# Tail of the MLA section: ordering of the last pair's value matmuls within the first output-projection block

A Trainium2 kernel in raw Bass, reviewed for correctness before it was run.

## The reference

~~~python
import math
import jax, jax.numpy as jnp
from jax import lax
import numpy as np
D_MODEL = 2048
BATCH = 1
SEQ = 256
DEPTH = 2
N_A = DEPTH // 2
N_B = DEPTH - N_A
DA_HEADS = 8
DA_HEAD_DIM = 128
DA_ROT = DA_HEAD_DIM // 4
DA_QKV = 3 * DA_HEADS * 2 * DA_HEAD_DIM
MLA_HEADS = 16
Q_LORA = 384
KV_LORA = 512
QK_NOPE = 128
QK_ROPE = 64
V_DIM = 128
D_FF = 4 * D_MODEL
ROPE_THETA = 500000.0
Q_BLOCK = 128
NORM_EPS = 1e-6
SUBLN_EPS = 1e-5
kernel_name = "yoco_diffattn_mla_hybrid"
def rms_norm(x, g, eps=NORM_EPS):
    xf = x.astype(jnp.float32)
    y = xf * lax.rsqrt(jnp.mean(xf * xf, axis=-1, keepdims=True) + eps)
    return (y * g.astype(jnp.float32)).astype(x.dtype)
def rope_cos_sin(positions, rot_dim, dtype):
    inv = ROPE_THETA ** (-jnp.arange(0, rot_dim, 2, dtype=jnp.float32) / rot_dim)
    ang = positions.astype(jnp.float32)[..., None] * inv
    return jnp.cos(ang).astype(dtype), jnp.sin(ang).astype(dtype)
def apply_rope(x, cos, sin):
    x1, x2 = jnp.split(x, 2, axis=-1)
    return jnp.concatenate([x1 * cos - x2 * sin, x2 * cos + x1 * sin], axis=-1)
def partial_rope(x, cos, sin, rot):
    return jnp.concatenate([apply_rope(x[..., :rot], cos, sin), x[..., rot:]], axis=-1)
def to_blocks(t):
    B, S = t.shape[:2]
    return jnp.moveaxis(t.reshape((B, S // Q_BLOCK, Q_BLOCK) + t.shape[2:]), 1, 0)
def from_blocks(t):
    t = jnp.moveaxis(t, 0, 1)
    return t.reshape((t.shape[0], t.shape[1] * t.shape[2]) + t.shape[3:])
def causal_softmax(s, blk_idx, seq):
    q_pos = blk_idx * Q_BLOCK + jnp.arange(Q_BLOCK)
    mask = jnp.arange(seq)[None, :] <= q_pos[:, None]
    return jax.nn.softmax(jnp.where(mask, s, -jnp.inf), axis=-1)
def diff_attention_core(q1, q2, k1, k2, v, lam):
    S = q1.shape[1]
    scale = DA_HEAD_DIM ** -0.5
    def block(args):
        qa, qb, i = args
        s1 = jnp.einsum('bqhd,bkhd->bhqk', qa, k1, preferred_element_type=jnp.float32) * scale
        s2 = jnp.einsum('bqhd,bkhd->bhqk', qb, k2, preferred_element_type=jnp.float32) * scale
        a = causal_softmax(s1, i, S) - lam * causal_softmax(s2, i, S)
        return jnp.einsum('bhqk,bkhe->bqhe', a.astype(v.dtype), v)
    out = lax.map(block, (to_blocks(q1), to_blocks(q2), jnp.arange(S // Q_BLOCK)))
    return from_blocks(out)
def diff_attention(h, w_qkv, lam_vecs, subln_g, w_o, cos, sin, layer_idx):
    B, S, _ = h.shape
    n_qk = DA_HEADS * 2 * DA_HEAD_DIM
    q, k, v = jnp.split(h @ w_qkv, [n_qk, 2 * n_qk], axis=-1)
    c, s_ = cos[:, :, None, :], sin[:, :, None, :]
    q = partial_rope(q.reshape(B, S, 2 * DA_HEADS, DA_HEAD_DIM), c, s_, DA_ROT)
    k = partial_rope(k.reshape(B, S, 2 * DA_HEADS, DA_HEAD_DIM), c, s_, DA_ROT)
    q = q.reshape(B, S, DA_HEADS, 2, DA_HEAD_DIM)
    k = k.reshape(B, S, DA_HEADS, 2, DA_HEAD_DIM)
    v = v.reshape(B, S, DA_HEADS, 2 * DA_HEAD_DIM)
    lam_init = 0.8 - 0.6 * math.exp(-0.3 * layer_idx)
    lv = lam_vecs.astype(jnp.float32)
    lam = jnp.exp(jnp.sum(lv[0] * lv[1])) - jnp.exp(jnp.sum(lv[2] * lv[3])) + lam_init
    o = diff_attention_core(q[..., 0, :], q[..., 1, :], k[..., 0, :], k[..., 1, :], v, lam)
    o = rms_norm(o, subln_g, eps=SUBLN_EPS) * (1.0 - lam_init)
    return o.reshape(B, S, DA_HEADS * 2 * DA_HEAD_DIM) @ w_o
def shared_latent_kv(x, kv_in_norm_g, w_dkv, kv_norm_g, w_ukv, cos, sin):
    B, S, _ = x.shape
    kv_a = rms_norm(x, kv_in_norm_g) @ w_dkv
    c_kv = rms_norm(kv_a[..., :KV_LORA], kv_norm_g)
    k_rope = apply_rope(kv_a[..., KV_LORA:], cos, sin)
    kv = (c_kv @ w_ukv).reshape(B, S, MLA_HEADS, QK_NOPE + V_DIM)
    return kv[..., :QK_NOPE], k_rope, kv[..., QK_NOPE:]
def mla_core(q_nope, q_rope, k_nope, k_rope, v):
    S = q_nope.shape[1]
    scale = (QK_NOPE + QK_ROPE) ** -0.5
    def block(args):
        qn, qr, i = args
        s = (jnp.einsum('bqhd,bkhd->bhqk', qn, k_nope, preferred_element_type=jnp.float32)
             + jnp.einsum('bqhr,bkr->bhqk', qr, k_rope, preferred_element_type=jnp.float32)) * scale
        p = causal_softmax(s, i, S)
        return jnp.einsum('bhqk,bkhd->bqhd', p.astype(v.dtype), v)
    out = lax.map(block, (to_blocks(q_nope), to_blocks(q_rope), jnp.arange(S // Q_BLOCK)))
    return from_blocks(out)
def mla_attention(h, w_dq, q_norm_g, w_uq, w_o, k_nope, k_rope, v, cos, sin):
    B, S, _ = h.shape
    cq = rms_norm(h @ w_dq, q_norm_g)
    q = (cq @ w_uq).reshape(B, S, MLA_HEADS, QK_NOPE + QK_ROPE)
    q_rope = apply_rope(q[..., QK_NOPE:], cos[:, :, None, :], sin[:, :, None, :])
    o = mla_core(q[..., :QK_NOPE], q_rope, k_nope, k_rope, v)
    return o.reshape(B, S, MLA_HEADS * V_DIM) @ w_o
def sq_relu_mlp(h, w_up, w_down):
    return jnp.square(jax.nn.relu(h @ w_up)) @ w_down
def setup_inputs(seed: int = 0) -> dict:
    key = jax.random.key(seed)
    ks = jax.random.split(key, 24)
    f32 = jnp.float32
    def w(k, shape, fan_in):
        return jax.random.normal(k, shape, f32) * (fan_in ** -0.5)
    def gain(k, shape):
        return 1.0 + 0.02 * jax.random.normal(k, shape, f32)
    return {
        "x": jax.random.normal(ks[0], (BATCH, SEQ, D_MODEL), f32),
        "positions": jnp.broadcast_to(jnp.arange(SEQ, dtype=jnp.int32), (BATCH, SEQ)),
        "a_norm_g": gain(ks[1], (N_A, D_MODEL)),
        "a_w_qkv": w(ks[2], (N_A, D_MODEL, DA_QKV), D_MODEL),
        "a_lambda": 0.1 * jax.random.normal(ks[3], (N_A, 4, DA_HEAD_DIM), f32),
        "a_subln_g": gain(ks[4], (N_A, 2 * DA_HEAD_DIM)),
        "a_w_o": w(ks[5], (N_A, DA_HEADS * 2 * DA_HEAD_DIM, D_MODEL), DA_HEADS * 2 * DA_HEAD_DIM),
        "kv_in_norm_g": gain(ks[6], (D_MODEL,)),
        "w_dkv": w(ks[7], (D_MODEL, KV_LORA + QK_ROPE), D_MODEL),
        "kv_norm_g": gain(ks[8], (KV_LORA,)),
        "w_ukv": w(ks[9], (KV_LORA, MLA_HEADS * (QK_NOPE + V_DIM)), KV_LORA),
        "b_norm_g": gain(ks[10], (N_B, D_MODEL)),
        "b_w_dq": w(ks[11], (N_B, D_MODEL, Q_LORA), D_MODEL),
        "b_q_norm_g": gain(ks[12], (N_B, Q_LORA)),
        "b_w_uq": w(ks[13], (N_B, Q_LORA, MLA_HEADS * (QK_NOPE + QK_ROPE)), Q_LORA),
        "b_w_o": w(ks[14], (N_B, MLA_HEADS * V_DIM, D_MODEL), MLA_HEADS * V_DIM),
        "mlp_norm_g": gain(ks[15], (DEPTH, D_MODEL)),
        "w_up": w(ks[16], (DEPTH, D_MODEL, D_FF), D_MODEL),
        "w_down": w(ks[17], (DEPTH, D_FF, D_MODEL), D_FF),
        "final_norm_g": gain(ks[18], (D_MODEL,)),
    }
def reference(x, positions, a_norm_g, a_w_qkv, a_lambda, a_subln_g, a_w_o,
              kv_in_norm_g, w_dkv, kv_norm_g, w_ukv,
              b_norm_g, b_w_dq, b_q_norm_g, b_w_uq, b_w_o,
              mlp_norm_g, w_up, w_down, final_norm_g):
    cos_a, sin_a = rope_cos_sin(positions, DA_ROT, x.dtype)
    cos_b, sin_b = rope_cos_sin(positions, QK_ROPE, x.dtype)
    k_nope = k_rope = v = None
    for l in range(DEPTH):
        if l < N_A:
            x = x + diff_attention(rms_norm(x, a_norm_g[l]), a_w_qkv[l], a_lambda[l],
                                   a_subln_g[l], a_w_o[l], cos_a, sin_a, l)
        else:
            j = l - N_A
            if j == 0:
                k_nope, k_rope, v = shared_latent_kv(x, kv_in_norm_g, w_dkv, kv_norm_g,
                                                     w_ukv, cos_b, sin_b)
            x = x + mla_attention(rms_norm(x, b_norm_g[j]), b_w_dq[j], b_q_norm_g[j],
                                  b_w_uq[j], b_w_o[j], k_nope, k_rope, v, cos_b, sin_b)
        x = x + sq_relu_mlp(rms_norm(x, mlp_norm_g[l]), w_up[l], w_down[l])
    return rms_norm(x, final_norm_g)
_drawn_inputs = setup_inputs
def setup_inputs(seed=0):
    import zlib
    import numpy as np
    out = dict(_drawn_inputs(seed))
    spreads = {}
    factors = {'a_subln_g': 4.101,
     'kv_in_norm_g': 8.0,
     'kv_norm_g': 8.0,
     'b_norm_g': 8.0,
     'b_q_norm_g': 8.0,
     'mlp_norm_g': 2.714,
     'final_norm_g': 2.868}
    for name, (base, spread) in spreads.items():
        noise = np.random.default_rng([zlib.crc32(name.encode()), seed]).standard_normal(out[name].shape)
        drawn = base * np.exp(spread * noise) if base else spread * noise
        out[name] = __import__('jax').numpy.asarray(drawn.astype(out[name].dtype))
    for name, factor in factors.items():
        out[name] = (out[name] * factor).astype(out[name].dtype)
    return out
~~~

## The kernel before

This version failed with a data race:

~~~text
PsumBankConflict: PSUM bank conflict (core 0): PE WRITE(side1) and the earlier DVE READ(side1) both use PSUM bank 5, partitions 0-31, and nothing orders them: the earlier instruction is DVE instruction #983 and engine PE is only synchronized with DVE instructions through #982. Two engines may not access one 2048-byte PSUM bank within the same 32-partition quadrant at the same time, reads included and whether or not their bytes overlap (here partitions 0-127 on DVE and 0-127 on PE): the bank is one single-ported RAM per partition and the hardware does not arbitrate. On trn2 the NEFF runs to completion and NRT reports TRAINIUM_NC_ERROR_TYPE_PSUM_COLLISION (NRT_EXEC_COMPLETED_WITH_ERR, code 1004), a colliding read can return corrupted data and a colliding Activation or DVE write is mostly dropped; measured for every pairing of a PE write, an Activation read or write and a DVE read or write in one block, clean across quadrants and across banks. Order the two with a semaphore wait, or put them on different banks. (neuron-cc's scheduler fences such pairs, in a pass concourse does not run; Tile serializes the accesses to each PSUM bank.)
Prior Instruction I-11019 : DVE TensorTensor wait:S[opB_hi]>=23 out=[dt.float32r@opB_set+6400:[[8192, 128], [512, 2], [1, 256]]] in=[dt.float32@side1_set:[[512, 128], [1, 512]], dt.float32@opB_set+6144:[[8192, 128], [512, 2], [1, 256]]] op=AluOpType.subtract  update:S[opB_lo]++1
[cut]
~~~

Parts that the change does not touch are left out, as marked.

~~~python
from contextlib import ExitStack
import concourse.bass as bass
import numpy as np
from concourse import mybir
F32 = mybir.dt.float32
F32R = mybir.dt.float32r
I32 = mybir.dt.int32
ALU = mybir.AluOpType
ACT = mybir.ActivationFunctionType
AX = mybir.AxisListType
P = 128
SEQ, D = 256, 2048
TT = SEQ // P
KC = D // P
NB = 512
DFF = 4 * D
DA_HEADS, DA_DIM, DA_ROT = 8, 128, 32
MLA_HEADS, Q_LORA, KV_LORA, NOPE, ROPE, VDIM = 16, 384, 512, 128, 64, 128
THETA = 500000.0
EPS, SUB_EPS = 1e-6, 1e-5
LAM_INIT = 0.2
DA_SCALE = float(DA_DIM) ** -0.5
MLA_SCALE = float(NOPE + ROPE) ** -0.5
MASKED = -3.0e38
KEYS = P + 2 * P
DA_PAIRS = DA_HEADS // 2
QUARTERS = DFF // D
JB = D // NB
MLA_PAIRS = MLA_HEADS // 2
B_QKV = 0
B_WO = B_QKV + 3 * DA_PAIRS
B_MLP = [B_WO + JB, 0]
B_DKV = B_MLP[0] + 2 * JB * QUARTERS
B_RQ = B_DKV + 1
B_MLA = B_RQ + 1
B_BWO = B_MLA + MLA_PAIRS // 2
B_MLP[1] = B_BWO + JB
B_END = B_MLP[1] + 2 * JB * QUARTERS
U_WO = (2 * DA_PAIRS, DA_PAIRS)
U_MLP = [(U_WO[0] + 2, U_WO[1] + 2), None]
U_DKV = (U_MLP[0][0] + 16, U_MLP[0][1] + 16)
U_MLA = (U_DKV[0] + 1, U_DKV[1] + 1)
U_BWO = (U_MLA[0] + MLA_PAIRS, U_MLA[1] + MLA_PAIRS)
U_MLP[1] = (U_BWO[0] + 2, U_BWO[1] + 2)
G_A, G_MLP, G_KVIN, G_B, G_KV, G_Q, G_SUB, G_END = 0, (16, 32), 48, 64, 80, 84, 87, 89
V_INIT, V_WO, V_MLP0, V_BWO, V_MLP1 = 0, 4, 8, 12, 16
TWO_PI = 2 * np.pi
# ... lines 48 to 55 left out
def rope_frequencies():
    a = np.float32(THETA) ** (-np.arange(0, DA_ROT, 2, dtype=np.float32) / np.float32(DA_ROT))
    b = np.float32(THETA) ** (-np.arange(0, ROPE, 2, dtype=np.float32) / np.float32(ROPE))
    return np.tile(np.concatenate([a, b]).astype(np.float32)[None], (P, 1))
def trunk(nc, x, positions, a_norm_g, a_w_qkv, a_lambda, a_subln_g, a_w_o, kv_in_norm_g, w_dkv, kv_norm_g,
# ... lines 61 to 64 left out
    W_QKV, W_O, W_BO = chunked(a_w_qkv[0]), chunked(a_w_o[0]), chunked(b_w_o[0])
    W_UP = [chunked(w_up[l]) for l in range(2)]
    W_DOWN = [chunked(w_down[l]) for l in range(2)]
    W_DKV, W_DQ, W_UKV, W_UQ = chunked(w_dkv), chunked(b_w_dq[0]), chunked(w_ukv), chunked(b_w_uq[0])
    x_tok = x[0].rearrange("(t p) n -> p t n", p=P)
    out_tok = out[0].rearrange("(t p) n -> p t n", p=P)
    with ExitStack() as ctx:
        def sb(name, shape, dt=F32):
            return ctx.enter_context(nc.sbuf_tensor(name, shape, dt))
        def psum(name, shape):
            return ctx.enter_context(nc.psum_tensor(name, shape, F32))
        def sem(name):
            return ctx.enter_context(nc.semaphore(name))
# ... lines 78 to 181 left out
        opB_hi = sem("opB_hi")
        opB_lo = sem("opB_lo")
        relu_done = sem("relu_done")
        hid_hi = sem("hid_hi")
# ... lines 186 to 197 left out
        def _(sp):
# ... lines 199 to 214 left out
            qkv(0, True)
            with sp.Fori(1, DA_PAIRS) as p:
                qkv(p, False)
            with sp.Fori(0, JB) as j:
# ... lines 219 to 243 left out
        def _(pool):
# ... lines 245 to 260 left out
            stream_scale(0)
            with pool.Fori(0, DA_PAIRS) as p:
                sub_norm(p)
            stream_scale(2)
# ... lines 265 to 269 left out
        def _(pe):
# ... lines 271 to 328 left out
                            done = tr(bank[:, SEQ * cc + P * t:SEQ * cc + P * t + P], xs[:, t, col:col + P], ident[:])
                    done.then_inc(xT_done, 1)
            pe.wait_ge(const_ready, 4)
            pe.wait_ge(gains_in, 16 * 8)
            tr(side[3][:, 0:G_END], gain_rows, ident[0:G_END, 0:G_END]).then_inc(gains_t, 1)
            pe.wait_ge(gains_ready, 2)
            def transpose_x_in(v):
                pe.wait_ge(x_in[v], 16)
                transpose_x(V_INIT + v)
            transpose_x_in(0)
            def transpose_qk(i, b0):
                pe.wait_ge(roped, i + 1)
                for hh in range(4):
                    for t in range(TT):
                        done = tr(side[b0 + hh // 2][:, SEQ * (hh % 2) + P * t:SEQ * (hh % 2) + P * t + P],
                                  stage[:, t, P * hh:P * hh + P], ident[:])
                done.then_inc(qkT_done, 1)
            def da_scores(p):
                pe.wait_ge(qkT_ready, 4 * p + 4)
                for m in range(4):
                    mm(side[m][:, 0:P], qT[:, m, 0:P], kT[:, m, 0:P], start=True, stop=True)
                    mm(side[m][:, P:KEYS], qT[:, m, P:SEQ], kT[:, m, :], start=True,
                       stop=True).then_inc(scores_done, 1)
            def transpose_attn(heads_before, b0, masks):
                pe.wait_ge(masked, masks)
                for h in range(2):
                    pe.wait_ge(attn_ready, 2 * heads_before + 2 * h + 2)
                    for k in range(3):
                        done = tr(side[b0 + h][:, P * k:P * k + P], attn[:, h, P * k:P * k + P], ident[:])
                    done.then_inc(attnT_done, 1)
            def da_values(p, v_drained, banks_read=None):
                pe.wait_ge(drained[0], v_drained)
                if banks_read is not None:
                    pe.wait_ge(qkT_ready, banks_read)
                for h in range(2):
                    pe.wait_ge(attnT_ready, 2 * p + h + 1)
                    cols = slice(2 * DA_DIM * h, 2 * DA_DIM * (h + 1))
                    mm(side[h][:, 0:SEQ], attnT[:, h, 0:P], kv_sb[:, 0, 0, cols], start=True, stop=True)
                    mm(side[h][:, SEQ:NB], attnT[:, h, P:2 * P], kv_sb[:, 0, 0, cols], start=True, stop=False)
                    mm(side[h][:, SEQ:NB], attnT[:, h, 2 * P:KEYS], kv_sb[:, 0, 1, cols], start=False,
                       stop=True).then_inc(pv_done, 1)
            def transpose_o(p):
                pe.wait_ge(o_ready, p + 1)
                for h in range(2):
                    for e in range(2):
                        for t in range(TT):
                            done = tr(side[h][:, SEQ * e + P * t:SEQ * e + P * t + P], o_sb[:, h, t, P * e:P * e + P],
                                      ident[:])
                    done.then_inc(oT_done, 1)
            def opA_ready(first):
                return lambda hf: pe.wait_ge(xT_lo, 4 * (first + hf // 2) + 4)
            def qkv(p, first):
                b = B_QKV + 3 * p
                prev = None if first else p - 1
                if first:
                    block_tok(b, 0, 0, opA, ready=opA_ready(V_INIT), aside={
                        0: lambda: transpose_x_in(1), 2: lambda: transpose_x_in(2), 4: lambda: transpose_x_in(3)})
                else:
                    block_tok(b, 0, 2 * p, opA, aside={0: lambda: da_scores(prev)})
                block_tok(b + 1, 1, p, opA, aside={2: lambda: transpose_qk(2 * p, 0)} if first else {
                    1: lambda: transpose_attn(2 * prev, 2, 4 * prev + 4),
                    2: lambda: transpose_qk(2 * p, 0),
                    4: lambda: da_values(prev, 4 * prev + 4, 4 * prev + 6)})
                aside = {3: lambda: transpose_qk(2 * p + 1, 2)}
                if not first:
                    aside[1] = lambda: transpose_o(prev)
                block_tok(b + 2, 0, 2 * p + 1, opA, aside=aside)
            qkv(0, True)
            with pe.Fori(1, DA_PAIRS) as p:
                qkv(p, False)
            last = DA_PAIRS - 1
            block_tok(B_WO, 1, U_WO[1], opB, ready=lambda hf: pe.wait_ge(opB_lo, 2 * hf + 2), aside={
                0: lambda: da_scores(last),
                3: lambda: transpose_attn(2 * last, 2, 4 * last + 4),
                4: lambda: da_values(last, 4 * last + 4),
                5: lambda: transpose_o(last)})
            def out_proj(b0, uses, v0):
                for j in range(1, JB):
                    s, ps = (j + 1) % 2, j % 2
                    block_tok(b0 + j, s, uses[s] + j // 2, opB, aside={
                        1: lambda: transpose_x(v0 + j - 1, ps, uses[ps] + (j - 1) // 2 + 1)})
            out_proj(B_WO, U_WO, V_WO)
            def mlp(l, v_in, v_out):
                u = U_MLP[l]
                def up(q):
                    with pe.Fori(0, JB // 2) as i:
                        for k in range(2):
                            block_feat(B_MLP[l] + 2 * JB * q + 2 * i + k, 1 - k, u[1 - k] + JB * q + i)
                def hidden_ready(q):
                    return lambda hf: pe.wait_ge(hid_lo, 2 * JB * (QUARTERS * l + q) + hf + 1)
                for j in range(JB):
                    s = (j + 1) % 2
                    block_feat(B_MLP[l] + j, s, u[s] + j // 2, ready=None if j else opA_ready(v_in), aside={} if j else {
                        1: lambda: transpose_x(v_in + JB - 1, 0, u[0])})
                with pe.Fori(0, QUARTERS - 1) as q:
                    with pe.Fori(0, JB // 2) as i:
                        for k in range(2):
                            block_tok(B_MLP[l] + 2 * JB * q + JB + 2 * i + k, 1 - k, u[1 - k] + JB * q + 2 + i, opB,
                                      ready=hidden_ready(q))
                    up(q + 1)
                q = QUARTERS - 1
                for j in range(JB):
                    s, ps = (j + 1) % 2, j % 2
                    aside = {}
                    if v_out is not None and j:
                        aside[1] = lambda: transpose_x(v_out + j - 1, ps, u[ps] + JB * q + 2 + (j - 1) // 2 + 1)
                    block_tok(B_MLP[l] + 2 * JB * q + JB + j, s, u[s] + JB * q + 2 + j // 2, opB,
                              ready=hidden_ready(q), aside=aside)
            mlp(0, V_WO, V_MLP0)
            def transpose_ckv():
                pe.wait_ge(drained[1], 2 * (U_DKV[1] + 1))
                pe.wait_ge(xT_lo, 4 * (V_MLP0 + JB))
                for k in range(2):
                    for cc in range(2):
                        for t in range(TT):
                            col = P * (2 * k + cc)
                            done = tr(side[k][:, SEQ * cc + P * t:SEQ * cc + P * t + P], stage[:, t, col:col + P], ident[:])
                    done.then_inc(latT_done, 1)
            block_tok(B_DKV, 1, U_DKV[1], opA, ready=opA_ready(V_MLP0), aside={
                1: lambda: transpose_x(V_MLP0 + JB - 1, 0, U_DKV[0])})
            block_tok(B_RQ, 0, U_DKV[0], opA, n=ROPE + Q_LORA, aside={2: transpose_ckv})
            pe.wait_ge(drained[0], 2 * (U_DKV[0] + 1))
            for c in range(3):
                for t in range(TT):
                    bank, col = (side[3], SEQ * c) if c < 2 else (side[2], SEQ)
                    done = tr(bank[:, col + P * t:col + P * t + P], kv_sb[:, 1, t, ROPE + P * c:ROPE + P * c + P], ident[:])
            pe.wait_ge(roped, 2 * DA_PAIRS + 1)
            for t in range(TT):
                done = tr(side[2][0:ROPE, P * t:P * t + P], kv_sb[:, 1, t, 0:ROPE], ident[:])
            done.then_inc(latT_done, 1)
            ckvT = chunks_of(opB, 12, 4)
            cqT = chunks_of(opA, 0, 3)
            qh = qT[:, 0:2, :]
            qr = qT[0:ROPE, 2:4, :]
            kh = kT[:, 0:2, :]
            def mla_transposes(p, par):
                pe.wait_ge(drained[1], 2 * (U_MLA[1] + p) + 2)
                pe.wait_ge(opB_lo, DA_PAIRS * 4 + p - 1)
                pe.wait_ge(attnT_ready, DA_HEADS + 2 * p)
                for h in range(2):
                    for t in range(TT):
                        done = tr(side[0][:, SEQ * h + P * t:SEQ * h + P * t + P],
                                  kv_sb[:, par, t, 2 * P * h:2 * P * h + P], ident[:])
                done.then_inc(qkT_done, 1)
                pe.wait_ge(roped, 2 * DA_PAIRS + 2 + p)
                for h in range(2):
                    for t in range(TT):
                        done = tr(side[1][:, SEQ * h + P * t:SEQ * h + P * t + P],
                                  stage[:, t, 192 * h:192 * h + P], ident[:])
                done.then_inc(qkT_done, 1)
                for h in range(2):
                    for t in range(TT):
                        done = tr(side[2][0:ROPE, SEQ * h + P * t:SEQ * h + P * t + P],
                                  stage[:, t, 192 * h + P:192 * h + P + ROPE], ident[:])
                done.then_inc(qkT_done, 1)
            def mla_scores(p):
                pe.wait_ge(qkT_ready, 2 * DA_PAIRS * 2 + 3 * p + 3)
                for h in range(2):
                    bank = side[3 * (1 - h)]
                    for q0, q1, k1, o0, o1 in ((0, P, P, 0, P), (P, SEQ, SEQ, P, KEYS)):
                        mm(bank[:, o0:o1], qh[:, h, q0:q1], kh[:, h, 0:k1], start=True, stop=False)
                        done = mm(bank[:, o0:o1], qr[:, h, q0:q1], krT[:, 0:k1], start=False, stop=True)
                    done.then_inc(scores_done, 1)
            def mla_values(p, par):
                for h in range(2):
                    pe.wait_ge(attnT_ready, DA_HEADS + 2 * p + h + 1)
                    v = slice(2 * P * h + P, 2 * P * (h + 1))
                    mm(side[1][:, SEQ * h:SEQ * (h + 1)], kv_sb[:, par, 0, v], attnT[:, h, 0:SEQ], start=True,
                       stop=False, skip_group_check=True)
                    done = mm(side[1][:, SEQ * h + P:SEQ * (h + 1)], kv_sb[:, par, 1, v], attnT[:, h, SEQ:KEYS],
                              start=False, stop=True, skip_group_check=True)
                done.then_inc(pv_done, 1)
            def mla_weightsT(p):
                transpose_attn(DA_HEADS + 2 * p, 2, 4 * DA_PAIRS + 2 * p + 2)
            def mla_pair(g, u, p, prev=True, prev2=True):
                b = B_MLA + g
                wait_set(1, U_MLA[1] + p)
                half_tok(b, 4 * u, 1, ckvT[0:2], first=True)
                if prev:
                    mla_transposes(p - 1, 1 - u)
                half_tok(b, 4 * u + 1, 1, ckvT[2:4], last=True)
                if prev:
                    mla_scores(p - 1)
                if prev2:
                    mla_values(p - 2, u)
                wait_set(0, U_MLA[0] + p)
                half_tok(b, 4 * u + 2, 0, cqT[0:2], n=Q_LORA, first=True)
                half_tok(b, 4 * u + 3, 0, cqT[2:3], n=Q_LORA, chunks=1, last=True)
                if prev:
                    mla_weightsT(p - 1)
            pe.wait_ge(latT_lo, 7)
            pe.wait_ge(krT_ready, 1)
            mla_pair(0, 0, 0, prev=False, prev2=False)
            mla_pair(0, 1, 1, prev2=False)
            with pe.Fori(1, MLA_PAIRS // 2) as g:
                mla_pair(g, 0, 2 * g)
                mla_pair(g, 1, 2 * g + 1)
            last_pair = MLA_PAIRS - 1
            def heads_ready(hf):
                pe.wait_ge(opB_lo, 4 * DA_PAIRS + hf + 1)
            def scores_and_values():
                mla_scores(last_pair)
                mla_values(last_pair - 1, 0)
            block_tok(B_BWO, 1, U_BWO[1], opB, ready=heads_ready, aside={
                0: lambda: mla_transposes(last_pair, 1),
                1: scores_and_values,
                3: lambda: mla_weightsT(last_pair),
                4: lambda: mla_values(last_pair, 1)})
            out_proj(B_BWO, U_BWO, V_BWO)
            mlp(1, V_BWO, None)
        @block.scalar
        def _(act):
            fn = nc.scalar.activation
            act.dma_start(pos_i[:], positions.rearrange("a (t p) -> p (a t)", p=P),
                          allow_slow_non_contiguous=True).then_inc(small_in, 16)
            act.dma_start(invf[:], freqs).then_inc(small_in, 16)
            act.dma_start(lam_rows, a_lambda.rearrange("a r n -> (a r n)").partition_broadcast(P).rearrange(
                "p (r n) -> p r n", r=4)).then_inc(small_in, 16)
            for row, g in ((G_A, a_norm_g[0]), (G_MLP[0], mlp_norm_g[0]), (G_MLP[1], mlp_norm_g[1]),
                           (G_KVIN, kv_in_norm_g), (G_B, b_norm_g[0]), (G_KV, kv_norm_g), (G_Q, b_q_norm_g[0]),
                           (G_SUB, a_subln_g[0])):
                n = g.shape[0] // P
                act.dma_start(gain_rows[row:row + n, :], g.rearrange("(c p) -> c p", p=P)).then_inc(gains_in, 16)
            def split(b, hf, kind=None):
                r = hf // 2
                c0, place = 2 * (hf % 2), 2 * (hf % 4)
                act.wait_ge(raw_ready[r], 16 * b + 16)
                if kind == "rq":
                    act.wait_ge(dq_ready[r], 16)
                if not isinstance(b, int) or 8 * b + hf >= 4:
                    act.wait_ge(pe_halves, 8 * b + hf - 3)
                if kind in ("dkv", "rq"):
                    for c in range(2):
                        k = 4 * r + c0 + c
                        parts = [(0, NB, G_KVIN)] if kind == "dkv" else [(0, ROPE, G_KVIN), (ROPE, ROPE + Q_LORA, G_B)]
                        for n0, n1, g in parts:
                            done = fn(whi[:, place + c, n0:n1], raw[:, r, c0 + c, n0:n1], ACT.Copy,
                                      scale=gains[:, g + k:g + k + 1])
                else:
                    n, ch = (Q_LORA, 2 - hf % 2) if kind == "mla" and r % 2 else (NB, 2)
                    done = fn(whi[:, place:place + ch, 0:n], raw[:, r, c0:c0 + ch, 0:n], ACT.Copy)
                done.then_inc(hi_ready, 1)
            def body(b, asides=None, kind=None, nxt=None):
                for hf in range(3, 11):
                    if hf < 8:
                        split(b, hf, kind)
                    else:
                        split(b + 1, hf - 8, nxt)
                    if asides and hf in asides:
                        asides[hf]()
            def used(b):
                act.wait_ge(pe_halves, 8 * b + 8)
            def x_squares(v, s, uses):
                act.wait_ge(drained[s], 2 * uses)
                j = v % JB
                for t in range(TT):
                    if v or t:
                        act.wait_ge(xsq, 2 * v + t)
                    fn(junk[:, 0, :], xs[:, t, NB * j:NB * j + NB], ACT.Square,
                       accum_out=xss[:, v // JB, t, j:j + 1]).then_inc(xsq, 1)
            def x_hi(v, gain):
                j = v % JB
                for k in range(2):
                    act.wait_ge(xT_done, 2 * v + k + 1)
                    for cc in range(2):
                        c = JB * j + 2 * k + cc
                        g = {} if gain is None else {"scale": gains[:, gain + c:gain + c + 1]}
                        fn(opA[:, c, 0, :], side[2 * (v % 2) + k][:, SEQ * cc:SEQ * cc + SEQ], ACT.Copy,
                           **g).then_inc(xT_hi, 1)
            def start_tables():
                act.wait_ge(trig_step, 15)
                tables = ((cosA, 1, 0, 16, 1.0, 1.0), (sinA, 0, 0, 16, -1.0, 1.0), (cosB, 1, 16, 32, 1.0, 1.0),
                          (sinB, 0, 16, 32, -1.0, 1.0))
                for tab, k, f0, n, s0, s1 in tables:
                    fn(tab[:, :, 0:n], trig[:, k, :, f0:f0 + n], ACT.Sin, scale=s0)
                    fn(tab[:, :, n:2 * n], trig[:, k, :, f0:f0 + n], ACT.Sin, scale=s1).then_inc(tables_ready, 1)
                act.wait_ge(lam_step, 2)
                fn(lam_s[:, 2:4], lam_s[:, 0:2], ACT.Exp).then_inc(lam_step, 1)
            def start_squares():
                for v in range(JB):
                    act.wait_ge(x_in[v], 16)
                    for t in range(TT):
                        if v or t:
                            act.wait_ge(xsq, 2 * v + t)
                        fn(junk[:, 0, :], xs[:, t, NB * v:NB * v + NB], ACT.Square,
                           accum_out=xss[:, 0, t, v:v + 1]).then_inc(xsq, 1)
            act.wait_ge(gains_ready, 2)
            x_hi(V_INIT, G_A)
            split(0, 0)
            split(0, 1)
            x_hi(V_INIT + 1, G_A)
            split(0, 2)
            def drain_scaled(b, s, dst, scale, n=NB):
                used(b)
                for t in range(TT):
                    fn(dst(t), acc[s][:, t, 0:n], ACT.Copy, scale=scale(t)).then_inc(drained[s], 1)
            def drain_qkv(b, s, dst, i=None):
                act.wait_ge(rs_ready, 1)
                if i is not None and not (isinstance(i, int) and i == 0):
                    act.wait_ge(qkT_done, i)
                drain_scaled(b, s, lambda t: dst[:, t, :], lambda t: rs[:, 0, t:t + 1])
            def copy_qkT(i, dst, b0):
                act.wait_ge(qkT_done, i + 1)
                for k in range(2):
                    fn(dst[:, 2 * k:2 * k + 2, :], side[b0 + k][:].rearrange("p (h t) -> p h t", h=2),
                       ACT.Copy).then_inc(qkT_ready, 1)
            def exps(maps_before, maps, banks, scale):
                for m in maps:
                    act.wait_ge(bias_ready, maps_before + m + 1)
                    for t, (c0, c1) in enumerate(((0, P), (P, KEYS))):
                        done = fn(prob[:, banks[m], c0:c1], prob[:, banks[m], c0:c1], ACT.Exp, scale=scale,
                                  bias=bias[:, banks[m], t:t + 1], accum_out=rowsum[:, banks[m], t:t + 1])
                    done.then_inc(exp_done, 1)
            def copy_attnT(heads_before, b0):
                for h in range(2):
                    act.wait_ge(attnT_done, heads_before + h + 1)
                    fn(attnT[:, h, :], side[b0 + h][:, 0:KEYS], ACT.Copy).then_inc(attnT_ready, 1)
            def o_squares(p):
                for h in range(2):
                    act.wait_ge(pv_done, 2 * p + h + 1)
                    for t in range(TT):
                        done = fn(junk[:, h, SEQ * t:SEQ * t + SEQ], side[h][:, SEQ * t:SEQ * t + SEQ], ACT.Square,
                                  accum_out=oss[:, 2 * h + t:2 * h + t + 1])
                done.then_inc(oss_ready, 1)
            def o_hi(p):
                for h in range(2):
                    act.wait_ge(oT_done, 2 * p + h + 1)
                    for e in range(2):
                        fn(opB[:, bass.ds(4 * p + 2 * h + e, 1), 0, :], side[h][:, SEQ * e:SEQ * e + SEQ].unsqueeze(1),
                           ACT.Copy, scale=gains[:, G_SUB + e:G_SUB + e + 1]).then_inc(opB_hi, 1)
            def qkv(p, first):
                b = B_QKV + 3 * p
                pv = None if first else p - 1
                body(b, {3: lambda: x_hi(V_INIT + 2, G_A), 5: lambda: x_hi(V_INIT + 3, G_A), 6: start_squares,
                         7: start_tables} if first else {
                    4: lambda: exps(4 * pv, (0, 1), (0, 1, 2, 3), DA_SCALE),
                    5: lambda: exps(4 * pv, (2, 3), (0, 1, 2, 3), DA_SCALE)})
                drain_qkv(b, 0, stage, 2 * p)
                body(b + 1, {5: lambda: copy_qkT(2 * p, qT, 0)} if first else {
                    4: lambda: copy_attnT(2 * pv, 2),
                    5: lambda: copy_qkT(2 * p, qT, 0),
                    7: lambda: o_squares(pv)})
                drain_qkv(b + 1, 1, stage, 2 * p + 1)
                asides = {6: lambda: copy_qkT(2 * p + 1, kT, 2)}
                if not first:
                    asides[4] = lambda: o_hi(pv)
                body(b + 2, asides)
                drain_qkv(b + 2, 0, kv_sb[:, 0])
            qkv(0, True)
            with act.Fori(1, DA_PAIRS) as p:
                qkv(p, False)
            last = DA_PAIRS - 1
            def rest():
                copy_attnT(2 * last, 2)
                o_squares(last)
                o_hi(last)
            body(B_WO, {4: lambda: exps(4 * last, (0, 1), (0, 1, 2, 3), DA_SCALE),
                        5: lambda: exps(4 * last, (2, 3), (0, 1, 2, 3), DA_SCALE), 7: rest})
            def out_proj(b0, uses, v0, gain):
                x_squares(v0, 1, uses[1] + 1)
                for j in range(1, JB):
                    s = (j + 1) % 2
                    body(b0 + j, {4: lambda: x_hi(v0 + j - 1, gain)})
                    x_squares(v0 + j, s, uses[s] + j // 2 + 1)
            out_proj(B_WO, U_WO, V_WO, G_MLP[0])
            def mlp(l, v_in, v_out, nxt, squares_from):
                u = U_MLP[l]
                def drain_up(b, s, t):
                    used(b)
                    for k in range(2):
                        fn(relu_sb[:, NB * k:NB * k + NB], acc[s][:, k, :], ACT.Relu).then_inc(relu_done, 1)
                def hid_hi_part(s, uses, t, j):
                    for k in range(2):
                        act.wait_ge(drained[s], 2 * uses + k + 1)
                        fn(opB[:, bass.ds(4 * j + 2 * k, 2), 0, :],
                           sq_sb[:, NB * k:NB * k + NB].rearrange("p (c t) -> p c t", c=2),
                           ACT.Copy).then_inc(hid_hi, 1)
                def up_block(q, i, k, asides=None):
                    b, s = B_MLP[l] + 2 * JB * q + 2 * i + k, 1 - k
                    body(b, asides)
                    t = JB * (QUARTERS * l + q) + 2 * i + k
                    drain_up(b, s, t)
                    hid_hi_part(s, u[s] + JB * q + i, t, 2 * i + k)
                for j in range(JB):
                    up_block(0, j // 2, j % 2, {} if j else {4: lambda: x_hi(v_in + JB - 1, G_MLP[l])})
                with act.Fori(0, QUARTERS - 1) as q:
                    with act.Fori(0, JB) as j:
                        body(B_MLP[l] + 2 * JB * q + JB + j)
                    with act.Fori(0, JB // 2) as i:
                        for k in range(2):
                            up_block(q + 1, i, k)
                q = QUARTERS - 1
                for j in range(JB):
                    s = (j + 1) % 2
                    asides = {}
                    if v_out is not None and j:
                        asides[4] = lambda: x_hi(v_out + j - 1, None)
                    if l == 1 and j == JB - 1:
                        for hf in range(3, 8):
                            split(B_MLP[l] + 2 * JB * q + JB + j, hf)
                    else:
                        body(B_MLP[l] + 2 * JB * q + JB + j, asides, nxt=nxt if j == JB - 1 else None)
                    x_squares(squares_from + j, s, u[s] + JB * q + 2 + j // 2 + 1)
            mlp(0, V_WO, V_MLP0, "dkv", V_MLP0)
            def latent(k, b, s, dst, n, c0):
                act.wait_ge(rs_ready, 3)
                used(b)
                for t in range(TT):
# ... lines 737 to 760 left out
            def mla_copies(p):
                for k, (dst, src) in enumerate(((kT[:, 0:2, :], side[0][:]), (qT[:, 0:2, :], side[1][:]))):
                    act.wait_ge(qkT_done, 2 * DA_PAIRS + 3 * p + k + 1)
                    fn(dst, src.rearrange("p (h t) -> p h t", h=2), ACT.Copy).then_inc(qkT_ready, 1)
                act.wait_ge(qkT_done, 2 * DA_PAIRS + 3 * p + 3)
                fn(qT[0:ROPE, 2:4, :], side[2][0:ROPE, :].rearrange("p (h t) -> p h t", h=2),
                   ACT.Copy).then_inc(qkT_ready, 1)
            def mla_exps(p):
                exps(4 * DA_PAIRS + 2 * p, (0, 1), (0, 1), MLA_SCALE)
            def mla_hi(p):
                act.wait_ge(pv_done, DA_HEADS + p + 1)
# ... lines 772 to 797 left out
            mla_pair(MLA_PAIRS // 2 - 1, 1, MLA_PAIRS - 1, nxt=None)
            last_pair = MLA_PAIRS - 1
            def mla_rest():
                copy_attnT(DA_HEADS + 2 * last_pair, 2)
                mla_hi(last_pair)
            def mla_exps_and_hi():
                mla_exps(last_pair)
                mla_hi(last_pair - 1)
            body(B_BWO, {3: lambda: mla_copies(last_pair), 5: mla_exps_and_hi, 7: mla_rest})
            out_proj(B_BWO, U_BWO, V_BWO, G_MLP[1])
            act.wait_ge(opB_lo, 4 * DA_PAIRS + MLA_PAIRS)
            act.dma_start(g_out, final_norm_g.partition_broadcast(P)).then_inc(g_out_in, 16)
            mlp(1, V_BWO, None, None, V_MLP1)
# ... lines 811 to 816 left out
        def _(dve):
# ... lines 818 to 962 left out
            def o_lo(p):
                for h in range(2):
                    dve.wait_ge(opB_hi, 4 * p + 2 * h + 2)
                    for e in range(2):
                        stt(out=opB[:, bass.ds(4 * p + 2 * h + e, 1), 1, :],
                            in0=side[h][:, SEQ * e:SEQ * e + SEQ].unsqueeze(1),
                            scalar=gains[:, G_SUB + e:G_SUB + e + 1],
                            in1=opB[:, bass.ds(4 * p + 2 * h + e, 1), 0, :].bitcast(F32), op0=ALU.mult,
                            op1=ALU.subtract).then_inc(opB_lo, 1)
            def qkv(p, first):
                b = B_QKV + 3 * p
# ... lines 974 to 981 left out
            qkv(0, True)
            with dve.Fori(1, DA_PAIRS) as p:
                qkv(p, False)
            last = DA_PAIRS - 1
            def rest():
                o_means(last)
# ... lines 988 to 1072 left out
            dve.wait_ge(drained[0], 2 * (U_DKV[0] + 1))
            dve.wait_ge(roped, 2 * DA_PAIRS)
            rotate(kv_sb[:, 1, :, 0:ROPE].unsqueeze(2), cosB, sinB, 1, ROPE, 2 * DA_PAIRS)
            latent_stats(1, Q_LORA)
            latent_lo(opA, 0, 3, lambda c: (side[3], SEQ * c) if c < 2 else (side[2], SEQ), 4, G_Q)
            def rope_mla(p):
                dve.wait_ge(drained[0], 2 * (U_MLA[0] + p) + 2)
                dve.wait_ge(roped, 2 * DA_PAIRS + 1 + p)
                rotate(stage[:, :, 0:Q_LORA].rearrange("p t (h w) -> p t h w", h=2)[:, :, :, NOPE:NOPE + ROPE], cosB,
                       sinB, 2, ROPE, 2 * DA_PAIRS + 1 + p)
            def mla_softmax(p):
                for m in range(2):
                    softmax_bias(4 * DA_PAIRS + 2 * p, m, side[3 * (1 - m)], MLA_SCALE)
            def mla_weights(p):
                dve.wait_ge(exp_done, 4 * DA_PAIRS + 2 * p + 2)
                nc.vector.reciprocal(rinv[:, 0:2, :], rowsum[:, 0:2, :]).then_inc(rinv_ready, 1)
                dve.wait_ge(rinv_ready, DA_PAIRS + p + 1)
                for h in range(2):
                    for t, (c0, c1) in enumerate(((0, P), (P, KEYS))):
                        ts_(attn[:, h, c0:c1], prob[:, h, c0:c1], rinv[:, h, t:t + 1], None,
                            ALU.mult).then_inc(attn_ready, 1)
            def mla_lo(p):
                dve.wait_ge(opB_hi, 4 * DA_PAIRS + p + 1)
                tt_(opB[:, bass.ds(2 * p, 2), 1, :], side[1][:].rearrange("p (h t) -> p h t", h=2),
                    opB[:, bass.ds(2 * p, 2), 0, :].bitcast(F32), ALU.subtract).then_inc(opB_lo, 1)
            def mla_pair(g, u, p, prev=True, prev2=True, nxt="mla"):
                b = B_MLA + g
# ... lines 1100 to 1117 left out
            mla_pair(MLA_PAIRS // 2 - 1, 1, MLA_PAIRS - 1, nxt=None)
            last_pair = MLA_PAIRS - 1
            def weights_and_lo():
                mla_weights(last_pair)
                mla_lo(last_pair - 1)
            body(B_BWO, {4: lambda: mla_softmax(last_pair), 6: weights_and_lo, 7: lambda: mla_lo(last_pair)})
            out_proj(B_BWO, U_BWO, V_BWO, G_MLP[1])
            mlp(1, V_BWO, None, None)
# ... lines 1126 to 1130 left out
_INS = ["x", "positions", "a_norm_g", "a_w_qkv", "a_lambda", "a_subln_g", "a_w_o", "kv_in_norm_g", "w_dkv",
        "kv_norm_g", "w_ukv", "b_norm_g", "b_w_dq", "b_q_norm_g", "b_w_uq", "b_w_o", "mlp_norm_g", "w_up", "w_down",
        "final_norm_g"]
def kernel(**inputs):
# ... lines 1135 to 1138 left out
    for name in _INS:
        a = np.ascontiguousarray(inputs[name])
        arrays[f"in_{name}"] = a
        args.append(nc.dram_tensor(f"in_{name}", a.shape, mybir.dt.from_np(a.dtype), kind="ExternalInput").ap())
    arrays["in_freqs"] = rope_frequencies()
    args.append(nc.dram_tensor("in_freqs", (P, 48), F32, kind="ExternalInput").ap())
    args.append(nc.dram_tensor("out_0", (1, SEQ, D), F32, kind="ExternalOutput").ap())
# ... lines 1146 to 1149 left out
~~~

## The change

The MLA pairs run as a software pipeline in which the value matmuls of a pair come two pairs later. The tail of that pipeline is folded into the first block of the output projection, where two pairs' value products follow each other through `side[1]`. The change wraps the last pair's values in `last_values`, which first waits on `opB_lo` until VectorE has taken the previous pair's residual out of the bank. The rest of the schedule stays as it is.

~~~diff
--- before.py
+++ after.py
@@ -525,16 +525,19 @@
                 mla_pair(g, 1, 2 * g + 1)
             last_pair = MLA_PAIRS - 1
             def heads_ready(hf):
                 pe.wait_ge(opB_lo, 4 * DA_PAIRS + hf + 1)
+            def last_values():
+                pe.wait_ge(opB_lo, 4 * DA_PAIRS + last_pair)
+                mla_values(last_pair, 1)
             def scores_and_values():
                 mla_scores(last_pair)
                 mla_values(last_pair - 1, 0)
             block_tok(B_BWO, 1, U_BWO[1], opB, ready=heads_ready, aside={
                 0: lambda: mla_transposes(last_pair, 1),
                 1: scores_and_values,
                 3: lambda: mla_weightsT(last_pair),
-                4: lambda: mla_values(last_pair, 1)})
+                4: last_values})
             out_proj(B_BWO, U_BWO, V_BWO)
             mlp(1, V_BWO, None)
         @block.scalar
         def _(act):
~~~

## The check

The check is the build for the chip, then a run in the instruction-level simulator with its race detector on. The run must end, and the outputs must be finite and agree with the reference within bounds. The ways it can end:

A. it passes
B. a data race: two accesses to the same memory (SBUF, PSUM or DRAM) that nothing orders, a PSUM bank conflict among them
C. a semaphore race: a wait that different increments can meet, or an increment or clear that is not ordered with a wait and can change what the wait sees
D. deadlock or hang: instructions wait on each other for ever, whether the build finds the cycle, the simulator stops, or the run times out
E. NaN or inf turns up in an output or on the way
F. wrong values: finite, but they differ from the reference by more than the check allows
G. a read of memory that was never written or still holds another tile's data, or an access out of bounds
H. the build refuses the kernel: no space, an operand or instruction that the hardware rules do not allow, or a check of the builder such as low-precision accumulation
I. the chip stops the program with an error

## The review, before the run

**What the change must order.** The reported DVE read waits for `opB_hi>=23` and reads `opB` at element 6144. A chunk is 512 elements, so this is chunk 12 = 2*6, which makes it `mla_lo(6)`, that is `mla_lo(last_pair - 1)`. The PE write is `mla_values(7, 1)` into `side[1]`. The PSUM page of the Trainium skill says two engines may not share a bank and quadrant at once, so PE needs a wait on that read.

**The count.** `o_lo` adds 4 per DA pair, so 16 in all. Each `mla_lo(p)` adds 1, so `opB_lo` reaches 16 + p + 1 after `mla_lo(p)`, which is 23 after `mla_lo(6)`. The new wait is `4 * DA_PAIRS + last_pair` = 16 + 7 = 23, which is exact. In the code shown only DVE increments `opB_lo`, in program order, so no other increment can satisfy the wait early.

**ACT's read of the same bank.** `mla_hi(6)` also reads `side[1]`. DVE waits `opB_hi >= 4 * DA_PAIRS + p + 1` = 23 before `mla_lo(6)`, so PE is ordered behind ACT through DVE. The `attnT_ready` wait inside `mla_values` is a second path, because ACT runs `mla_rest` after `mla_exps_and_hi`.

**Deadlock.**
- PE aside 3, `mla_weightsT(7)`, already waits for `mla_weights(7)`, the first half of DVE's aside 6. `mla_lo(6)` is the very next DVE work.
- `mla_lo(6)` needs `mla_hi(6)`, from ACT's aside 5. That needs `pv_done >= 15`, given by `mla_values(6)` in PE aside 1.
- ACT's half 7 needs `pe_halves >= 8b + 4`, and PE has finished halves 0 to 3 by aside 4.
- Nothing that leads to 23 depends on `mla_values(7)`. The old run reached this PE write after DVE had issued the read, which fits.
- Count 24 comes from `mla_lo(7)`, after `mla_values(7)`. It is awaited only by `heads_ready(7)`, later in PE order.

**Other turns of `side[1]`.**
- `mla_transposes(7)` waits for 16 + 6 = 22, so `mla_lo(5)` is finished.
- `mla_values(6)` follows `mla_scores(7)`, whose `qkT_ready` wait covers ACT's copy out of `side[1]`.
- `transpose_x(12)` in `out_proj` comes after `heads_ready(7)`, which waits for 24, so `mla_lo(7)` is finished.
- Inside the pair loop a `mla_transposes` with its own `opB_lo` wait separates successive value products. Only the tail lacked one.

**Other banks.** `side[0]` and `side[3]` hold scores, and `transpose_attn` waits on `masked` (16 + 14 + 2 = 32). `side[2]` and `side[3]` hold transposed weights, and `mla_values(7)` waits on `attnT_ready` before `transpose_x(13)` reuses them.

**SBUF reuse.**
- `attnT`: `copy_attnT` for pair 7 follows `mla_hi(6)`, which waited for `pv_done` 15, so PE has finished reading the old weights.
- `opB` chunks 12 to 15 hold `ckvT`. `mla_hi(6)` and `mla_hi(7)` overwrite them after `pv_done` 15 and 16, behind PE's last `ckvT` read.
- `kv_sb` parity is right: pair 6 uses 0, pair 7 uses 1.
- `g_out` is loaded after `opB_lo >= 24`, which follows every attention read; the definition of `g_out` is cut.

**PSUM accumulation.** `mla_values` opens the second head's columns only after the first head's group has ended, so clearing the bank's bits loses no partial sum. Operands and shapes are unchanged.

**Least trust.** The old run stopped at this race, so the rest of `B_BWO`, the second `out_proj`, `mlp(1, ...)` and the final norm were not exercised by it. The first two and most of the MLP reuse layer 0's code with shifted counts: `hidden_ready` uses `QUARTERS * l + q`, `xsq` uses `2 * v + t`, and v runs on to 19. These counts are consistent. The final store, DVE's `out_proj` and PE's `block_tok` are among the lines left out. An unordered pair there, such as the `g_out` load against an alias, is the main remaining risk.

Chances: A 0.77, B 0.10, C 0.02, D 0.03, E 0.01, F 0.04, G 0.01, H 0.01, I 0.01

Forecast: A

## The result

The version passed the check.

## Why

**The bank that raced.** `mla_values(6)` and `mla_values(7)` both write `side[1]` inside the block `B_BWO`. Between them, ACT (`mla_hi(6)`) and DVE (`mla_lo(6)`) must read the first product out.

The failing read waits for `S[opB_hi]>=23` and takes `opB_set+6144`. A chunk of `opB` is 512 elements, so this is chunk 12 = 2*6 and the read is `mla_lo(6)`. The new line `pe.wait_ge(opB_lo, 4 * DA_PAIRS + last_pair)` waits for 16 + 7 = 23. The DA pairs add 16 and each `mla_lo(p)` adds one, so 23 is reached exactly when `mla_lo(6)` completes.

The two runs decide this. The versions differ only in this wait; one failed on this pair of accesses and the other passed.

**Why the older waits did not help.** In every loop trip `mla_transposes` stands between two value products and carries its own `opB_lo` wait. In the tail, `mla_transposes(7)` comes before `mla_values(6)` and waits for 16 + 7 - 1 = 22, which reaches no further than `mla_lo(5)`.

The wait for `attn_ready` in `transpose_attn` covers the last scaling in `mla_weights(7)`. In `weights_and_lo` that is the DVE work right before `mla_lo(6)`. This fits the message: PE was synchronized through #982 and the read was #983. It missed by one instruction.

**ACT's read.** `mla_lo(6)` itself waits for `opB_hi` 23, which by the counts `mla_hi(6)` gives (its increment is among the lines left out), so the same wait puts PE behind ACT too. The `attnT_ready` wait inside `mla_values(7)` is a second path, because ACT runs `mla_rest` after `mla_exps_and_hi`.

**No cycle.** `mla_lo(6)` needs `mla_hi(6)`, which needs `pv_done` 8 + 6 + 1 = 15 from `mla_values(6)`. PE issues that in aside 1, before the new wait in aside 4. Nothing on the way to 23 needs `mla_values(7)`.

**Slips that would break it (not run).**
- A target of 22, copied from the form in `mla_transposes`, would add no order. PE has already passed that count in aside 0, and the earlier version raced all the same.
- A target of 24 would deadlock. In PE order the wait stands before `mla_values(7)`. Count 24 comes from `mla_lo(7)`, which needs `mla_hi(7)`, which needs `pv_done` 16 from those same matmuls.
- The wait placed after `mla_values(7)` would let the write go first, as before.

**After the tail.** `transpose_x(12)` writes `side[1]` again only after `heads_ready(7)` has waited for 24, so `mla_lo(7)` is done.

**Not settled.** The pass covers the second output projection, the second MLP and the final norm, but the parts left out cannot be checked line by line here. No timing is shown, so the cost of the wait is unknown. Whether the earlier version would have given wrong numbers in the simulator is not shown either.

## On a chip

No chip run is shown. The order on `side[1]` rests on the increment attached to the DVE instruction itself (`.then_inc(opB_lo, 1)`), which the PSUM page of the Trainium skill says fires at completion. The simulator pass leaves open the speed on the chip.

## The review in hindsight

The forecast was right. The step that decided it was reading the failing instruction from its offset: element 6144 is chunk 12, so the read is `mla_lo(6)`, and `opB_lo` stands at 23 once it is done. The review then traced 23 back to `mla_values(6)` and found nothing that needs `mla_values(7)`, which closed the deadlock question. It also explained why only the tail was exposed: in the loop a `mla_transposes` with an `opB_lo` wait lies between value products.

One statement is inexact. The review says count 24 is "awaited only by `heads_ready(7)`, later in PE order". ACT also waits for it, in `act.wait_ge(opB_lo, 4 * DA_PAIRS + MLA_PAIRS)`, and the review itself relies on that wait for `g_out`. The slip does no harm, because that wait comes after ACT's whole second output projection and holds up nothing that leads to 23.

The 0.10 kept for another race was aimed at lines left out, and the pass found none.

## What to carry to other kernels

When a software pipeline's tail is unrolled by hand, list the stages that stood between two uses of each PSUM bank in the loop, and check that the tail still has a wait that does their work. A wait on the same semaphore earlier in the tail may cover only the previous turn of the bank, as 22 did here against the needed 23. For each added wait, count its target to the exact reader, check that the bank's readers on other engines are ordered too, then trace that reader's own needs back to work issued before the wait.
